# A change to a kernel

A Trainium2 kernel in Tile for eight cores. Each change is traced through the code before it is run; then its result is given, and at the end why.

## The inputs

From the reference program:

~~~python
D_MODEL = 1024
BATCH = 1
SEQ = 2048
DEPTH = 2
CHUNK = 64
N_EVEN = (DEPTH + 1) // 2
N_ODD = DEPTH // 2
A_WIDTH = D_MODEL // 2
A_HEAD_DIM = 128
A_HEADS = A_WIDTH // A_HEAD_DIM
A_SUB = 8
A_NSUB = CHUNK // A_SUB
B_WIDTH = D_MODEL // 2
B_HEAD_DIM = 64
B_HEADS = B_WIDTH // B_HEAD_DIM
B_DECAY_LORA = 64
B_ICL_LORA = 64
B_VRES_LORA = 32
C_WIDTH = D_MODEL
C_BLOCKS = 4
C_BLOCK_DIM = C_WIDTH // C_BLOCKS
C_CONV = 4
C_POW = 8.0
EVEN_SPLITS = (A_WIDTH, 2 * A_WIDTH, 3 * A_WIDTH, 4 * A_WIDTH, 4 * A_WIDTH + B_WIDTH, 4 * A_WIDTH + 2 * B_WIDTH, 4 * A_WIDTH + 3 * B_WIDTH, 4 * A_WIDTH + 4 * B_WIDTH)
EVEN_COLS = 4 * A_WIDTH + 5 * B_WIDTH
ODD_COLS = 2 * C_WIDTH
DEEPNORM_ALPHA = (2.0 * DEPTH) ** 0.25
DEEPNORM_BETA = (8.0 * DEPTH) ** -0.25
LN_EPS = 1e-5
RMS_EPS = 1e-6
B_GN_EPS = B_HEAD_DIM * 1e-5
kernel_name = 'hybrid_hgrn2_rwkv7_rglru_deepnorm_encoder'
_first_inputs = setup_float32
_narrow_inputs = setup_float32
~~~

The reference program's inputs, by name, type and shape, before any split over the cores:

~~~text
x: bfloat16 [1, 2048, 1024]
c: bfloat16 [1, 1024]
ada_w: bfloat16 [2, 1024, 3072]
ada_b: bfloat16 [2, 3072]
ln_g: bfloat16 [2, 1024]
ln_b: bfloat16 [2, 1024]
ev_w_in: bfloat16 [1, 1024, 4608]
ev_w_out: bfloat16 [1, 1024, 1024]
a_lb_logits: bfloat16 [1, 512]
a_norm_g: bfloat16 [1, 512]
b_mu: bfloat16 [1, 5, 512]
b_w0: bfloat16 [1, 512]
b_w1: bfloat16 [1, 512, 64]
b_w2: bfloat16 [1, 64, 512]
b_a0: bfloat16 [1, 512]
b_a1: bfloat16 [1, 512, 64]
b_a2: bfloat16 [1, 64, 512]
b_kk: bfloat16 [1, 512]
b_ka: bfloat16 [1, 512]
b_rk: bfloat16 [1, 8, 64]
b_gn_g: bfloat16 [1, 512]
b_gn_b: bfloat16 [1, 512]
b_vmu: bfloat16 [0, 512]
b_v0: bfloat16 [0, 512]
b_v1: bfloat16 [0, 512, 32]
b_v2: bfloat16 [0, 32, 512]
od_w_in: bfloat16 [1, 1024, 2048]
od_conv_w: bfloat16 [1, 4, 1024]
od_conv_b: bfloat16 [1, 1024]
od_wa: bfloat16 [1, 4, 256, 256]
od_ba: bfloat16 [1, 4, 256]
od_wx: bfloat16 [1, 4, 256, 256]
od_bx: bfloat16 [1, 4, 256]
od_lam: bfloat16 [1, 1024]
od_w_out: bfloat16 [1, 1024, 1024]
~~~

## The kernel

This version passes the check below. Parts that the changes do not touch are left out, as marked.

~~~python
import ml_dtypes
import numpy as np
import concourse.bass as bass
from concourse import mybir
ACT = mybir.ActivationFunctionType
ALU = mybir.AluOpType
AX = mybir.AxisListType
BF = mybir.dt.bfloat16
F32 = mybir.dt.float32
U16 = mybir.dt.uint16
GROUPS = [list(range(8))]
SQRT2 = 2.0 ** 0.5
# ... lines 13 to 18 left out
    for nm in ("b_w0", "b_a0", "b_kk", "b_ka", "b_gn_g", "b_gn_b"):
# ... lines 20 to 25 left out
    strict = (p < f).astype(np.float32)
    incl = (p <= f).astype(np.float32)
# ... lines 28 to 44 left out
def kernel(tc, ins, outs):
    nc = tc.nc
    V, S, G, T = nc.vector, nc.scalar, nc.gpsimd, nc.tensor
    pid = nc.partition_id()
# ... lines 49 to 51 left out
    def tt(out, a, b, op=ALU.mult, e=None):
        (e or V).tensor_tensor(out=out, in0=a, in1=b, op=op)
    def ts(out, a, s1, s2=None, op0=ALU.mult, op1=ALU.add, e=None):
        if s2 is None:
            (e or V).tensor_scalar(out=out, in0=a, scalar1=s1, scalar2=None, op0=op0)
        else:
            (e or V).tensor_scalar(out=out, in0=a, scalar1=s1, scalar2=s2, op0=op0, op1=op1)
    def stt(out, a, s, b, op0=ALU.mult, op1=ALU.add):
        V.scalar_tensor_tensor(out=out, in0=a, scalar=s, in1=b, op0=op0, op1=op1)
    def act(out, a, f, bias=None, scale=None):
        kw = {}
        if bias is not None:
            kw["bias"] = bias
        if scale is not None:
            kw["scale"] = scale
        S.activation(out=out, in_=a, func=f, **kw)
    from contextlib import ExitStack
    with ExitStack() as es:
# ... lines 70 to 75 stand in the diff
            def tile(self, shape, dt, name=None, tag=None):
# ... lines 77 to 84 stand in the diff
                        v = flat[0:shape[0], 0:n // 2]
                        if dt != BF:
                            v = v.bitcast(dt)
                        if len(shape) > 2:
                            nm = "abcdef"[:len(shape) - 1]
                            v = v.rearrange("p (" + " ".join(nm) + ") -> p " + " ".join(nm), **{a: d for a, d in zip(nm, shape[1:])})
                        return v
                raise ValueError((name, n))
        cp = sb = Pool(CLS, "c")
# ... lines 94 to 96 left out
        def sml(dt=F32, shape=(128, 512)):
            return pz.tile(list(shape), dt, name="sml", tag="sml")
        def smlA(dt=F32, shape=(128, 512)):
            return pa.tile(list(shape), dt, name="smlA", tag="smlA")
        def big(shape=(128, 512), f=None):
            return [(f or sml)(shape=shape) for _ in range(2)]
        def sa_(shape, dt=BF, name="t"):
            return ap_.tile(list(shape), dt, name=name)
        def st(shape, dt=BF, name="t"):
# ... lines 106 to 129 stand in the diff
        lo2 = cp.tile([128, 64], BF, name="lo2")
        c16 = cp.tile([128, c16n.shape[1] - 128], BF, name="c16")
        cf = cp.tile([128, cfn.shape[1]], F32, name="cf")
        cu = cp.tile([128, cun.shape[1]], U16, name="cu")
        ev = ins["ev_w_in"][0].rearrange("(k p) n -> p k n", p=128)
        evB = [ev[:, :, o:o + 512] for o in (2048, 2560, 3072, 4096)]
        evA = ev[:, :, 0:2048].rearrange("p k (q n) -> p k q n", q=4)
# ... lines 137 to 146 stand in the diff
        bd2 = c16[:, 640:642]
        eye64 = c16[:, 642:706]
        mA = [cu[:, 32 * i:32 * i + 32] for i in range(6)]
        mB = [cu[:, 192 + 128 * i:192 + 128 * i + 128] for i in range(7)]
        identf = cf[:, 0:128]
        epsc = cp.tile([128, 3], F32, name="epsc")
# ... lines 153 to 169 stand in the diff
            pm = sml(shape=(128, 4))
            for i in range(3):
                for k in range(8):
                    T.matmul(pm[:, i:i + 1], lhsT=ada[:, l, k, 128 * i:128 * i + 128], rhs=cond[:, k:k + 1], start=(k == 0), stop=(k == 7))
            mo = cp.tile([128, 4], F32, name=f"mo{l}")
            V.memset(mo[:, 3:4], 0.0)
            tt(mo[:, 0:3], pm[:, 0:3], adab[:, l, :], ALU.add)
            if l == 0:
                loads_after_mod0(mo)
            me = cp.tile([128, 8, 4], F32, name=f"me{l}")
            with tc.collective(replica_groups=GROUPS, shared_outs=[me[:]], sems=1) as cc:
                inc = cc.remote_dma_broadcast_einops(me[:], mo[:], remote_sem=cc.sems[0], repeat="R p f -> S p R f")
                cc.wait_inc(cc.sems[0], inc, acquire=[me[:]])
            md = cp.tile([128, 24], F32, name=f"md{l}")
            V.tensor_copy(out=md[:].rearrange("p (r i) -> p r i", i=3), in_=me[:, :, 0:3])
            ts(md[:, 8:24], md[:, 8:24], 1.0, op0=ALU.add)
# ... lines 186 to 195 stand in the diff
            px = sml(BF, (128, 4, 2, 128))
            for kk in range(4):
                for c in range(2):
                    T.transpose(px[:, kk, c, :], xo[:, c, 128 * (4 * h + kk):128 * (4 * h + kk) + 128], ident)
# ... lines 200 to 205 left out
        HH = [cp.tile([128, 2, 8, 2, 2, 128], BF, name=f"H{q}") for q in range(2)]
        H = [HH[q // 2][:, q % 2] for q in range(4)]
        with tc.collective(replica_groups=GROUPS, shared_outs=[h[:] for h in H], sems=4) as cc:
            for q in range(4):
                inc = cc.remote_dma_broadcast_einops(
                    H[q][:].rearrange("p r k c t -> p r (k c t)"), hTo[:, 2 * q:2 * q + 2].rearrange("p k c t -> p (k c t)"),
                    remote_sem=cc.sems[q], repeat="R p f -> S p R f")
                cc.wait_inc(cc.sems[q], inc, acquire=[H[q][:]])
        wA = cp.tile([128, 8, 4, 128], BF, name="wA")
        gnb = cp.tile([128, 2, 64], BF, name="gnb")
        ang = cp.tile([128, 128], BF, name="ang")
# ... lines 217 to 224 stand in the diff
            ld_(out=lo2[0:64, :], in_=ins["b_w2"][0])
            ld_(out=lo2[64:128, :], in_=ins["b_a2"][0])
# ... lines 227 to 233 stand in the diff
            ld_(out=SM2[0:32, :], in_=ins["od_conv_w"][0].rearrange("i (k p) -> (i k) p", p=128))
# ... lines 235 to 244 stand in the diff
            tt(wl1[:, 0, :, q, :], wl[:, :, q, :], wl1[:, 1, :, q, :], ALU.subtract)
        zT = st([128, 4, 256], name="zT")
# ... lines 247 to 257 left out
        hp = st([128, 2, 2, 128], name="hp")
        V.tensor_copy(out=hp[:].rearrange("p j c t -> p j (c t)"), in_=php[:])
        hall = st([128, 8, 2, 2, 128], name="hall")
        with tc.collective(replica_groups=GROUPS, shared_outs=[hall[:]], sems=1) as cc:
# ... lines 262 to 321 stand in the diff
            tt(hid[:, c, :, 1:128], h5[:, 0, c, :, 1:128], h5[:, 1, c, :, 0:127], ALU.add)
            tt(hid[:, c, 1:8, 0:1], h5[:, 0, c, 1:8, 0:1], h5[:, 1, c, 0:7, 127:128], ALU.add)
        tt(hid[:, 1, 0, 0:1], h5[:, 0, 1, 0, 0:1], h5[:, 1, 0, 7, 127:128], ALU.add)
        V.tensor_copy(out=hid[:, 0, 0, 0:1], in_=h5[:, 0, 0, 0, 0:1])
        hidf = hid[:].rearrange("p c r t -> p (c r t)")
        act(hidf[0:64, :], hidf[0:64, :], ACT.Tanh)
        half = cp.tile([128, 4], F32, name="half")
# ... lines 329 to 336 stand in the diff
            pl = big()
# ... lines 338 to 348 left out
        Bcf = Bc[:].rearrange("p j t -> p (j t)")
        V.tensor_tensor_scan(out=Bcf, data0=rst[:].rearrange("p j t -> p (j t)"), data1=ld[:], initial=0.0, op0=ALU.mult, op1=ALU.add)
        cm = cp.tile([128, 8], F32, name="cm")
        V.tensor_copy(out=cm[:], in_=Bc[:, :, 63])
        gs_ = cp.tile([128, 8], F32, name="gs_")
# ... lines 354 to 384 stand in the diff
        ts(kfac[:], tha[:], half[:, 2:3], half[:, 3:4])
        kh = st([128, 1024], name="kh")
        tt(kh[:], kB[:], kfac[:])
        AR = st([128, 8, 2, 128], name="AR")
        Bt = st([128, 8, 128], name="Bt")
# ... lines 390 to 402 stand in the diff
            for j in range(4):
                sl = slice(128 * (4 * jh + j), 128 * (4 * jh + j) + 128)
                T.transpose(pt[:, j, 0, :], vB[:, sl], ident)
                T.transpose(pt[:, j, 1, :], gB[:, sl], ident)
            V.tensor_copy(out=VG[:, 4 * jh:4 * jh + 4].rearrange("p j q c n -> p j q (c n)"), in_=pt[:])
        RW = st([128, 8, 2, 2, 64], name="RW")
        TBK = st([128, 8, 2, 2, 64], name="TBK")
        for j4 in range(4):
            pt = sml(BF, (128, 2, 3, 128))
            for jj in range(2):
                j = 2 * j4 + jj
                T.transpose(pt[:, jj, 0, :], AR[:, j, 0, :], ident)
                T.transpose(pt[:, jj, 1, :], Bt[:, j, :], ident)
                T.transpose(pt[:, jj, 2, :], Kt[:, j, :], ident)
            V.tensor_copy(out=RW[:, 2 * j4:2 * j4 + 2, :, 0, :], in_=pt[:, :, 0, :].rearrange("p j (c n) -> p j c n", c=2))
            act(TBK[:, 2 * j4:2 * j4 + 2].rearrange("p j q c n -> p j q (c n)"), pt[:, :, 1:3, :], ACT.Copy)
        pbn = sml(shape=(128, 8, 2))
        for j in range(8):
            T.matmul(pbn[:, j, :], lhsT=bon[:, 128 * j:128 * j + 128], rhs=bd2, start=True, stop=True)
# ... lines 422 to 443 stand in the diff
        for g in range(4):
            gl = slice(4 * g, 4 * g + 4)
            V.copy_predicated(out=Y[:, gl], mask=mB[0].unsqueeze(1).broadcast_to([128, 4, 128]), data=SCf[:, gl, 0, :])
            px = sml(BF, (128, 4, 128))
# ... lines 448 to 453 stand in the diff
            return t.rearrange("p g (b two m) -> p g b two m", two=2, m=m)[:, :, :, odd, :]
        for lv in range(1, 7):
            m = LEVELS_B[lv]
            for g in range(4):
                gl = slice(4 * g, 4 * g + 4)
# ... lines 459 to 468 left out
            if lv < 6:
                m2 = 2 * m
                for g in range(4):
                    gl = slice(4 * g, 4 * g + 4)
                    px = sml(shape=(128, 4, 64 // m2, m2))
                    for i in range(4):
                        T.matmul(px[:, i], lhsT=Y[:, 4 * g + i, :], rhs=halves(ident, m2, 0), start=True, stop=True)
                    if g % 2:
# ... lines 477 to 482 stand in the diff
            pw = sml(shape=(128, 4, 128))
            for i in range(4):
                T.matmul(pw[:, i, :], lhsT=Y[:, 4 * g + i, :], rhs=RWf[:, 4 * g + i, :], start=True, stop=True)
            act(WZ[:, 4 * g:4 * g + 4].rearrange("p j q n -> p j (q n)"), pw[:], ACT.Copy)
        GT = st([128, 8, 64], name="GT")
        GH = st([128, 8, 64], F32, name="GH")
        pg = sml(shape=(128, 8, 64))
        for j in range(8):
            for c in range(2):
                T.matmul(pg[64 * c:64 * c + 64, j, :], lhsT=WZ[:, 2 * j + c, 0, :], rhs=TBK[:, j, 0, c, :], start=True, stop=True)
        tt(GT[:], pg[:], eye64.unsqueeze(1).broadcast_to([128, 8, 64]), ALU.add)
        ph = sml(shape=(128, 8, 64))
        for j in range(8):
            for c in range(2):
                T.matmul(ph[64 * c:64 * c + 64, j, :], lhsT=TBK[:, j, 0, c, :], rhs=WZ[:, 2 * j + c, 1, :], start=True, stop=False)
                T.matmul(ph[64 * c:64 * c + 64, j, :], lhsT=TBK[:, j, 1, c, :], rhs=VG[:, j, 0, c, :], start=False, stop=True)
        tt(GH[:], ph[:], gs_[:].unsqueeze(2).broadcast_to([128, 8, 64]))
        Rh = st([128, 8, 128], name="Rh")
        for jh in range(2):
            pr_ = sml(shape=(128, 4, 128))
            for j in range(4):
                for c in range(2):
                    jj = 4 * jh + j
                    T.matmul(pr_[64 * c:64 * c + 64, j, :], lhsT=WZ[:, 2 * jj + c, 0, :], rhs=SC[:, jj, c, 1, :], start=True, stop=True)
            tt(Rh[:, 4 * jh:4 * jh + 4, :], pr_[:], AR[:, 4 * jh:4 * jh + 4, 1, :], ALU.add)
        Sall = st([128, 8, 64], name="Sall")
        G.memset(Sall[0:64, 0, :], 0.0)
# ... lines 510 to 517 stand in the diff
            for j in range(8):
                T.matmul(py[:, j, :], lhsT=SC[:, j, c, 1, :], rhs=WZ[:, 2 * j + c, 1, :], start=True, stop=False)
                T.matmul(py[:, j, :], lhsT=SC[:, j, c, 3, :], rhs=VG[:, j, 0, c, :], start=False, stop=False)
                T.matmul(py[:, j, :], lhsT=Rh[pr, j, :], rhs=Sall[pr, j, :], start=False, stop=True)
                pst = sml(shape=(128, 64))
                if c == 1 and j == 7:
                    continue
                T.matmul(pst[pr, :], lhsT=GT[pr, j, :], rhs=Sall[pr, j, :], start=True, stop=True)
                if j < 7:
                    stt(Sall[pr, j + 1, :], pst[pr, :], gs_[pr, j:j + 1], GH[pr, j, :])
                else:
                    stt(T0[:], pst[pr, :], gs_[pr, j:j + 1], GH[pr, j, :])
# ... lines 530 to 559 stand in the diff
        fA = sa_([128, 1024], F32, name="fA")
# ... lines 561 to 563 left out
        for n in range(2):
            sl = slice(512 * n, 512 * n + 512)
# ... lines 566 to 577 left out
        iA = sa_([128, 8, 128], name="iA")
        gA = sa_([128, 8, 128], name="gA")
        for rh in range(4):
            pi = smlA(shape=(128, 2, 2, 128))
            for r in range(2):
                for k in range(8):
                    T.matmul(pi[:, r].rearrange("p q n -> p (q n)"), lhsT=H[k // 2][:, 2 * rh + r, k % 2, bass.ds(par, 1), :].rearrange("p c t -> p (c t)"), rhs=wA[:, k, 2:4, :].rearrange("p q n -> p (q n)"),
# ... lines 585 to 591 stand in the diff
        DGb = sa_([128, 8, 32], name="DGb")
        G.memset(DGb[:], 0.0)
# ... lines 594 to 602 left out
        D = fA[:]
        poff = None
        for li, m in enumerate((1, 2, 4, 8, 16, 32, 64)):
# ... lines 606 to 615 left out
            Dv = D.rearrange("p (n two) -> p n two", two=2)
# ... lines 617 to 623 stand in the diff
        for h in range(2):
            rl = slice(4 * h, 4 * h + 4)
            V.tensor_copy(out=PT[0:64, rl, 64:128], in_=poff[h][0:64, :, 64:128])
# ... lines 627 to 643 left out
        V.tensor_copy(out=flag[:], in_=cf[:, bass.ds(pid + 128, 1)])
        V.tensor_copy(out=cD[:, 0:1], in_=flag[:])
# ... lines 646 to 649 left out
        V.tensor_copy(out=sfin[:], in_=SL[:, 8, :])
        sall = sa_([128, 8, 128], name="sall")
        with tc.collective(replica_groups=GROUPS, shared_outs=[sall[:]], sems=1) as cc:
            inc = cc.remote_dma_broadcast_einops(sall[:], sfin[:], remote_sem=cc.sems[0], repeat="R p f -> S p R f")
            cc.wait_inc(cc.sems[0], inc, acquire=[sall[:]])
        sin = sa_([128, 128], F32, name="sin")
        V.tensor_copy(out=sin[:], in_=sall[:, bass.ds(head * 2, 1), :].rearrange("p r n -> p (r n)"))
# ... lines 657 to 667 left out
        V.tensor_reduce(out=os_[:], in_=osq[:], axis=AX.X, op=ALU.add)
        act(os_[:], os_[:], ACT.Ln, scale=1.0 / 128, bias=epsc[:, 1:2])
        act(os_[:], os_[:], ACT.Exp, scale=-0.5)
        on = sa_([128, 8, 128], name="on")
# ... lines 672 to 698 left out
        wo[1] = cp.tile([128, 8, 1024], BF, name="wo1")
        nc.sync.dma_start(out=wo[1][:], in_=ins["od_w_out"][0].rearrange("(k p) n -> p k n", p=128))
        wg = cp.tile([128, 2, 8, 256], BF, name="wg")
        for i, nm in enumerate(("od_wa", "od_wx")):
            nc.sync.dma_start(out=wg[:, i], in_=ins[nm][0].rearrange("g (m p) n -> p (g m) n", p=128))
        for l in range(1, 2):
            gb = big(f=smlA)
            for k in range(8):
# ... lines 707 to 723 stand in the diff
            for c in range(2):
                py = big()
                for n in range(2):
                    sl = slice(512 * n, 512 * n + 512)
# ... lines 728 to 780 left out
        V.tensor_copy(out=tail[:], in_=XC[:, :, :, 128:131])
        tr = st([128, 8, 48], name="tr")
        with tc.collective(replica_groups=GROUPS, shared_outs=[tr[:]], sems=1) as cc:
            inc = cc.remote_dma_broadcast_einops(tr[:], tail[:].rearrange("p m c f -> p (m c f)"), remote_sem=cc.sems[0], repeat="R p f -> S p R f")
            cc.wait_inc(cc.sems[0], inc, acquire=[tr[:]])
# ... lines 786 to 836 left out
        V.tensor_copy(out=as_[:], in_=a4[:, :, :, 0])
# ... lines 838 to 841 left out
        V.tensor_tensor_scan(out=flat(hs), data0=flat(av), data1=flat(uu), initial=0.0, op0=ALU.mult, op1=ALU.add)
        cxo = cp.tile([128, 8, 2, 2], F32, name="cxo")
        ssum = cp.tile([128, 8, 2], F32, name="ssum")
        V.tensor_reduce(out=ssum[:], in_=thg[:, 0].rearrange("p m (c t) -> p m c t", c=2), axis=AX.X, op=ALU.add)
# ... lines 846 to 848 left out
        V.tensor_copy(out=cxo[:, :, :, 1], in_=h4[:, :, :, 127])
        cxa = cp.tile([128, 8, 32], F32, name="cxa")
        with tc.collective(replica_groups=GROUPS, shared_outs=[cxa[:]], sems=1) as cc:
            inc = cc.remote_dma_broadcast_einops(cxa[:], cxo[:].rearrange("p m c q -> p (m c q)"), remote_sem=cc.sems[0], repeat="R p f -> S p R f")
            cc.wait_inc(cc.sems[0], inc, acquire=[cxa[:]])
        cxv = cxa[:].rearrange("p r (m c q) -> p q m c r", m=8, c=2)
        CAH = cp.tile([128, 2, 8, 2, 8], F32, name="CAH")
# ... lines 856 to 862 left out
        V.tensor_tensor_scan(out=PHo[:].rearrange("p m s -> p (m s)"), data0=CAH[:, 0].rearrange("p m c r -> p (m c r)"),
                             data1=CAH[:, 1].rearrange("p m c r -> p (m c r)"), initial=0.0, op0=ALU.mult, op1=ALU.add)
        V.tensor_copy(out=PHs[:, :, 1:17], in_=PHo[:])
# ... lines 866 to 870 left out
        V.tensor_tensor_scan(out=flat(hs), data0=flat(av), data1=flat(uu), initial=0.0, op0=ALU.mult, op1=ALU.add)
# ... lines 872 to 875 left out
        OA = [cp.tile([128, 8, 1024], BF, name=f"OA{c}") for c in range(2)]
        od = outs[0][0].rearrange("(c r p) d -> p c r d", c=2, p=128)
        for c in range(2):
            tt(xn1[:, c, :], xn1[:, c, :], lnr[:, 1, 0, :])
            tt(xn1[:, c, :], xn1[:, c, :], lnr[:, 1, 1, :], ALU.add)
            with tc.collective(replica_groups=GROUPS, shared_outs=[OA[c][:]], sems=1) as cc:
                inc = cc.remote_dma_broadcast_einops(OA[c][:], xn1[:, c, :], remote_sem=cc.sems[0], repeat="R p f -> S p R f")
                cc.wait_inc(cc.sems[0], inc, acquire=[OA[c][:]])
            for hh in range(2):
                nc.sync.dma_start(out=od[:, c, 4 * hh:4 * hh + 4, :], in_=OA[c][:, 4 * hh:4 * hh + 4, :])
~~~

## The check

Each version is built for the chip and then run in the instruction-level simulator with its race detector on. The run must end, and the outputs must be finite and agree with the reference within bounds. A version can fail by a data race, a semaphore race, a deadlock, NaN or inf, wrong values, a read of memory that it has not written, or a refusal by the build. The simulator fills memory that was never written with NaN and refuses most reads of bytes that still belong to an earlier tile. Tile gives a tile its slot at its first write; tiles of one tag take their slots in the order in which the code first writes them, while other ready work may be reordered; a deadlock over slots is found when the kernel is built.

## Change 1, to the kernel above

~~~diff
--- before.py
+++ after.py
@@ -70,6 +70,7 @@
         sp = es.enter_context(tc.sbuf_pool(name="sp", bufs=1))
         CLS = [(2112, 13), (4224, 10), (8192, 4), (16384, 4)]
         CLSA = [(2048, 8), (4608, 2)]
+        SHARED = ("GT", "hp", "wl", "gAt0", "gAt1", "yc", "yn", "CAH", "cxa", "tr", "Dn2", "Dn4", "sin")
         class Pool:
             def __init__(self, cls, pre):
                 self.cls, self.pre = cls, pre
@@ -77,8 +78,14 @@
                 n = 4 if dt == F32 else 2
                 for d in shape[1:]:
                     n *= d
+                if name in SHARED:
+                    flat = sp.tile([128, 512], BF, name=name, tag="c1024", bufs=7)
+                    v = flat[0:shape[0], 0:n // 2]
+                    v = v.bitcast(dt) if dt != BF else v
+                    nm = "abcdef"[:len(shape) - 1]
+                    return v.rearrange("p (" + " ".join(nm) + ") -> p " + " ".join(nm), **{a: d for a, d in zip(nm, shape[1:])}) if len(shape) > 2 else v
                 if n <= 1024:
-                    return sp.tile(list(shape), dt, name=name)
+                    return sp.tile(list(shape), dt, name=name, **({"tag": tag} if tag else {}))
                 for sz, bufs in self.cls:
                     if n <= sz:
                         flat = sp.tile([128, sz // 2], BF, name=name, tag=f"{self.pre}{sz}", bufs=bufs)
@@ -106,24 +113,22 @@
             return sb.tile(list(shape), dt, name=name)
         ld_ = nc.sync.dma_start
         la_ = nc.scalar.dma_start
-        SM1 = cp.tile([22, 128], BF, name="SM1")
+        cT = cp.tile([128, 8], BF, name="cT")
+        SM1 = cp.tile([14, 128], BF, name="SM1")
         cI = cp.tile([128, 128], BF, name="cI")
         ada = cp.tile([128, 2, 8, 384], BF, name="ada")
         xo = cp.tile([128, 2, 1024], BF, name="xo")
         VR = cp.tile([8, 2, 64], BF, name="VR")
         xs = ins["x"][0].rearrange("(c r p) d -> p c r d", p=128, c=2)
-        ld_(out=SM1[0:8, :], in_=ins["c"][0].rearrange("(k p) -> k p", p=128))
-        la_(out=ada[:, 0], in_=ins["ada_w"][0].rearrange("(k p) n -> p k n", p=128))
+        adw = [ins["ada_w"][l].rearrange("(k p) n -> p k n", p=128) for l in range(2)]
+        ld_(out=cT[:], in_=ins["c"][0].rearrange("(k p) -> p k", p=128))
+        for h in range(2):
+            la_(out=ada[:, 0, 4 * h:4 * h + 4], in_=adw[0][:, 4 * h:4 * h + 4])
         ld_(out=cI[:], in_=nc.inline_tensor(np.ascontiguousarray(c16n[:, 0:128]), name="cid")[:])
-        ld_(out=SM1[8:14, :], in_=ins["ada_b"].rearrange("l (g p) -> (l g) p", p=128))
-        ld_(out=SM1[14:22, :], in_=ins["b_mu"][0][3:5].rearrange("q (m p) -> (q m) p", p=128))
+        ld_(out=SM1[0:6, :], in_=ins["ada_b"].rearrange("l (g p) -> (l g) p", p=128))
+        ld_(out=SM1[6:14, :], in_=ins["b_mu"][0][3:5].rearrange("q (m p) -> (q m) p", p=128))
         for c in range(2):
             la_(out=xo[:, c, :], in_=xs[:, c, bass.ds(pid, 1), :].rearrange("p r d -> p (r d)"))
-        for c in range(2):
-            ld_(out=VR[0:3, c, :], in_=ins["b_mu"][0][0:3, bass.ds(pid * 64, 64)])
-            for i, nm in enumerate(("b_w0", "b_a0", "b_kk", "b_ka")):
-                ld_(out=VR[3 + i:4 + i, c, :], in_=ins[nm][:, :])
-            ld_(out=VR[7:8, c, :], in_=ins["b_rk"][0])
         wB = cp.tile([128, 8, 4, 64], BF, name="wB")
         wl = cp.tile([128, 4, 2, 64], BF, name="wl")
         wz = cp.tile([128, 8, 512], BF, name="wz")
@@ -137,10 +142,12 @@
         def loads_after_mod0(mo):
             V.tensor_copy(out=wB[0:1, 0, 0, 0:1], in_=mo[0:1, 0:1])
             with tc.manual_schedule(engines={mybir.EngineType.SP}):
-                for q in range(4):
+                for q in range(3):
                     ld_(out=wB[:, :, q, :], in_=evB[q][:, :, bass.ds(pid * 64, 64)])
-                ld_(out=wl[:, :, 0, :], in_=ins["b_w1"][0].rearrange("(m p) n -> p m n", p=128))
-                ld_(out=wl[:, :, 1, :], in_=ins["b_a1"][0].rearrange("(m p) n -> p m n", p=128))
+                ld_(out=VR[0:3], in_=ins["b_mu"][0][0:3, bass.ds(pid * 64, 64)].unsqueeze(1).broadcast_to([3, 2, 64]))
+                for i, nm in enumerate(("b_w0", "b_a0", "b_kk", "b_ka")):
+                    ld_(out=VR[3 + i:4 + i], in_=ins[nm][:, :].unsqueeze(1).broadcast_to([1, 2, 64]))
+                ld_(out=VR[7:8], in_=ins["b_rk"][0].unsqueeze(1).broadcast_to([1, 2, 64]))
         ident = cI[:]
         mask4 = c16[:, 0:512].rearrange("p (a b) -> p a b", a=4)
         bdones = c16[:, 512:640]
@@ -153,17 +160,16 @@
         G.memset(epsc[:, 0:1], 64e-5)
         G.memset(epsc[:, 1:2], 1e-6)
         G.memset(epsc[:, 2:3], 0.5e-5)
-        psm = sml(BF, (128, 32))
-        T.transpose(psm[:, 0:22], SM1[:], ident[0:22, 0:22])
-        sm1 = cp.tile([128, 22], BF, name="sm1")
-        V.tensor_copy(out=sm1[:], in_=psm[:, 0:22])
-        cT = sm1[:, 0:8]
-        adab = sm1[:, 8:14].rearrange("p (l g) -> p l g", l=2)
-        muz = sm1[:, 14:22].rearrange("p (q m) -> p q m", q=2)
+        psm = sml(BF, (128, 16))
+        T.transpose(psm[:, 0:14], SM1[:], ident[0:14, 0:14])
+        sm1 = cp.tile([128, 14], BF, name="sm1")
+        V.tensor_copy(out=sm1[:], in_=psm[:, 0:14])
+        adab = sm1[:, 0:6].rearrange("p (l g) -> p l g", l=2)
+        muz = sm1[:, 6:14].rearrange("p (q m) -> p q m", q=2)
         cth = cp.tile([128, 8], F32, name="cth")
         cond = cp.tile([128, 8], BF, name="cond")
-        act(cth[:], cT, ACT.Tanh, scale=0.5)
-        stt(cth[:], cth[:], 1.0, cT, op0=ALU.add, op1=ALU.mult)
+        act(cth[:], cT[:], ACT.Tanh, scale=0.5)
+        stt(cth[:], cth[:], 1.0, cT[:], op0=ALU.add, op1=ALU.mult)
         ts(cond[:], cth[:], 0.5)
         mods = [None, None]
         def modulation(l):
@@ -186,10 +192,6 @@
             mods[l] = md
             return md
         md = modulation(0)
-        psv = smlA(BF, (128, 8))
-        T.transpose(psv[:], VR[:].rearrange("r c n -> r (c n)"), ident[0:8, 0:8])
-        vf = cp.tile([128, 8], F32, name="vf")
-        V.tensor_copy(out=vf[:], in_=psv[:])
         hTo = cp.tile([128, 8, 2, 128], BF, name="hTo")
         pxs = []
         for h in range(2):
@@ -217,8 +219,11 @@
         SM2 = cp.tile([80, 128], BF, name="SM2")
         wo = [cp.tile([128, 8, 1024], BF, name="wo0"), None]
         lnr = cp.tile([128, 2, 2, 1024], BF, name="lnr")
-        V.tensor_copy(out=wz[0:1, 0, 0:1], in_=hTo[0:1, 7, 0, 0:1])
+        V.tensor_copy(out=wB[0:1, 0, 3, 0:1], in_=hTo[0:1, 7, 0, 0:1])
         with tc.manual_schedule(engines={mybir.EngineType.SP}):
+            ld_(out=wB[:, :, 3, :], in_=evB[3][:, :, bass.ds(pid * 64, 64)])
+            ld_(out=wl[:, :, 0, :], in_=ins["b_w1"][0].rearrange("(m p) n -> p m n", p=128))
+            ld_(out=wl[:, :, 1, :], in_=ins["b_a1"][0].rearrange("(m p) n -> p m n", p=128))
             ld_(out=wz[:], in_=ev[:, :, 3584:4096])
             ld_(out=c16[:], in_=nc.inline_tensor(np.ascontiguousarray(c16n[:, 128:]), name="c16d")[:])
             ld_(out=cf[:], in_=nc.inline_tensor(cfn, name="cfd")[:])
@@ -227,7 +232,7 @@
             ld_(out=cu[:], in_=nc.inline_tensor(cun, name="cud")[:])
             for q in range(4):
                 ld_(out=wA[:, :, q, :], in_=evA[:, :, q, bass.ds(head * 128, 128)])
-            ld_(out=ada[:, 1], in_=ins["ada_w"][1].rearrange("(k p) n -> p k n", p=128))
+            ld_(out=ada[:, 1], in_=adw[1])
             for i, nm in enumerate(("b_gn_g", "b_gn_b")):
                 ld_(out=gnb[:, i, :], in_=ins[nm][0].unsqueeze(0).broadcast_to([128, 64]))
             ld_(out=ang[:], in_=ins["a_norm_g"][0][bass.ds(head * 128, 128)].unsqueeze(0).broadcast_to([128, 128]))
@@ -235,10 +240,42 @@
             for i, apx in enumerate((ins["od_conv_b"][0], ins["od_ba"][0].rearrange("g n -> (g n)"), ins["od_bx"][0].rearrange("g n -> (g n)"),
                                      ins["od_lam"][0], ins["ln_g"][0], ins["ln_b"][0])):
                 ld_(out=SM2[32 + 8 * i:40 + 8 * i, :], in_=apx.rearrange("(k p) -> k p", p=128))
-            ld_(out=wo[0][:], in_=ins["ev_w_out"][0].rearrange("(k p) n -> p k n", p=128))
-            for l in range(2):
-                for i, nm in enumerate(("ln_g", "ln_b")):
-                    ld_(out=lnr[:, l, i, :], in_=ins[nm][l].unsqueeze(0).broadcast_to([128, 1024]))
+        U = []
+        def bproj(grp):
+            P = [big() for _ in grp]
+            PH = None
+            for k in range(8):
+                for i, q in enumerate(grp):
+                    for n in range(2):
+                        for c in range(2):
+                            T.matmul(P[i][n][64 * c:64 * c + 64, :], lhsT=wB[:, k, q, :],
+                                     rhs=H[k // 2][:, 4 * n:4 * n + 4, k % 2, c, :], start=(k == 0), stop=(k == 7))
+            if grp[0] == 0:
+                PH = smlA(shape=(128, 4))
+                for i, q in enumerate(grp):
+                    for k in range(8):
+                        T.matmul(PH[64:128, i:i + 1], lhsT=wB[:, k, q, :], rhs=H[k // 2][:, 7, k % 2, 0, 127:128], start=(k == 0), stop=(k == 7))
+            for i, q in enumerate(grp):
+                if q < 3:
+                    u = st([128, 1032], name=f"U{q}")
+                    G.memset(u[0:64, 0:1], 0.0)
+                    V.tensor_copy(out=u[64:128, 0:1], in_=PH[64:128, i:i + 1])
+                    for n in range(2):
+                        act(u[:, 1 + 512 * n:513 + 512 * n], P[i][n][:], ACT.Copy)
+                    U.append(u)
+                else:
+                    gth = st([128, 1024], F32, name="gth")
+                    for n in range(2):
+                        sl = slice(512 * n, 512 * n + 512)
+                        act(gth[:, sl], P[i][n][:], ACT.Tanh, scale=0.5)
+                        stt(gB[:, sl], gth[:, sl], 1.0, P[i][n][:], op0=ALU.add, op1=ALU.mult)
+        gB = st([128, 1024], name="gB")
+        bproj((0, 1, 2))
+        psv = smlA(BF, (128, 8))
+        T.transpose(psv[:], VR[:].rearrange("r c n -> r (c n)"), ident[0:8, 0:8])
+        vf = cp.tile([128, 8], F32, name="vf")
+        V.tensor_copy(out=vf[:], in_=psv[:])
+        bproj((3,))
         wl1 = cp.tile([128, 2, 4, 2, 64], BF, name="wl1")
         for q in range(2):
             tt(wl1[:, 1, :, q, :], wl[:, :, q, :], muz[:, q, :].unsqueeze(2).broadcast_to([128, 4, 64]))
@@ -262,60 +299,39 @@
             inc = cc.remote_dma_broadcast_einops(hall[:].rearrange("p r j c t -> p r (j c t)"), hp[:].rearrange("p j c t -> p (j c t)"),
                                                  remote_sem=cc.sems[0], repeat="R p f -> S p R f")
             cc.wait_inc(cc.sems[0], inc, acquire=[hall[:]])
-        U = []
-        for grp in ((0, 1, 2), (3,)):
-            P = [big() for _ in grp]
-            PH = None
-            for k in range(8):
-                for i, q in enumerate(grp):
-                    for n in range(2):
-                        for c in range(2):
-                            T.matmul(P[i][n][64 * c:64 * c + 64, :], lhsT=wB[:, k, q, :],
-                                     rhs=H[k // 2][:, 4 * n:4 * n + 4, k % 2, c, :], start=(k == 0), stop=(k == 7))
-            if grp[0] == 0:
-                PH = smlA(shape=(128, 4))
-                for i, q in enumerate(grp):
-                    for k in range(8):
-                        T.matmul(PH[64:128, i:i + 1], lhsT=wB[:, k, q, :], rhs=H[k // 2][:, 7, k % 2, 0, 127:128], start=(k == 0), stop=(k == 7))
-            for i, q in enumerate(grp):
-                if q < 3:
-                    u = st([128, 1032], name=f"U{q}")
-                    G.memset(u[0:64, 0:1], 0.0)
-                    V.tensor_copy(out=u[64:128, 0:1], in_=PH[64:128, i:i + 1])
-                    for n in range(2):
-                        act(u[:, 1 + 512 * n:513 + 512 * n], P[i][n][:], ACT.Copy)
-                    U.append(u)
-                else:
-                    gth = st([128, 1024], F32, name="gth")
-                    gB = st([128, 1024], name="gB")
-                    for n in range(2):
-                        sl = slice(512 * n, 512 * n + 512)
-                        act(gth[:, sl], P[i][n][:], ACT.Tanh, scale=0.5)
-                        stt(gB[:, sl], gth[:, sl], 1.0, P[i][n][:], op0=ALU.add, op1=ALU.mult)
-        modulation(1)
+        V.tensor_copy(out=wo[0][0:1, 0, 0:1], in_=hp[0:1, 0, 0, 0:1])
+        with tc.manual_schedule(engines={mybir.EngineType.SP}):
+            ld_(out=wo[0][:], in_=ins["ev_w_out"][0].rearrange("(k p) n -> p k n", p=128))
+            for l in range(2):
+                for i, nm in enumerate(("ln_g", "ln_b")):
+                    ld_(out=lnr[:, l, i, :], in_=ins[nm][l].unsqueeze(0).broadcast_to([128, 1024]))
         om = cp.tile([128, 3], F32, name="om")
         ts(om[:], vf[:, 0:3], -1.0, 1.0)
         rkv = []
         for q in range(3):
-            tmp = sb.tile([128, 1024], BF, name="lerp_t", tag="lerp_t")
+            tmp = st([128, 1024], name="lerp_t")
             o = st([128, 1024], name=f"lp{q}")
             ts(tmp[:], U[q][:, 0:1024], vf[:, q:q + 1])
             stt(o[:], U[q][:, 1:1025], om[:, q:q + 1], tmp[:])
             rkv.append(o)
         rB, kB, vB = rkv
-        psc = smlA(BF, (128, 80))
-        T.transpose(psc[:], SM2[:], ident[0:80, 0:80])
-        cvf = cp.tile([128, 10, 8], F32, name="cvf")
-        V.tensor_copy(out=cvf[:].rearrange("p a b -> p (a b)"), in_=psc[:])
-        for l in range(1):
-            gb = big(f=smlA)
-            for k in range(8):
-                T.matmul(gb[k // 4][:, 128 * (k % 4):128 * (k % 4) + 128], lhsT=mods[l][:, 16 + k:17 + k].broadcast_to([128, 128]), rhs=identf, start=True, stop=True)
-            GBt = st([128, 1024], name="GBt")
-            for n in range(2):
-                ts(GBt[:, 512 * n:512 * n + 512], gb[n][:], 0.5 / SQRT2)
-            for k in range(8):
-                tt(wo[l][:, k, :], wo[l][:, k, :], GBt[:], e=G)
+        nkk = cp.tile([128, 1], F32, name="nkk")
+        ts(nkk[:], vf[:, 5:6], -1.0)
+        kkn = st([128, 1024], name="kkn")
+        ts(kkn[:], kB[:], nkk[:])
+        k2 = st([128, 1024], name="k2")
+        tt(k2[:], kkn[:], kkn[:])
+        pn = big()
+        for n in range(2):
+            T.matmul(pn[n][:], lhsT=bdones, rhs=k2[:, 512 * n:512 * n + 512], start=True, stop=True)
+        rs = st([128, 1024], F32, name="rs")
+        for n in range(2):
+            ts(rs[:, 512 * n:512 * n + 512], pn[n][:], 1e-24, op0=ALU.max)
+        S.preload_act_table_set("natural_log_exp_and_others")
+        act(rs[:], rs[:], ACT.Ln)
+        rsb = st([128, 1024], name="rsb")
+        act(rsb[:], rs[:], ACT.Exp, scale=-0.5)
+        tt(kkn[:], kkn[:], rsb[:])
         hid = st([128, 2, 8, 128], name="hid")
         h5 = hall[:].rearrange("p r j c t -> p j c r t")
         for c in range(2):
@@ -329,8 +345,6 @@
         ts(half[:, 0:2], vf[:, 3:5], 0.5)
         ts(half[:, 2:3], vf[:, 6:7], 0.5)
         ts(half[:, 3:4], vf[:, 6:7], -0.5, 1.0)
-        nkk = cp.tile([128, 1], F32, name="nkk")
-        ts(nkk[:], vf[:, 5:6], -1.0)
         tha = st([128, 1024], F32, name="tha")
         ld = st([128, 1024], F32, name="ld")
         for q, (dst, hc) in enumerate(((ld, 0), (tha, 1))):
@@ -354,31 +368,15 @@
         tt(gs_[:], Bc[:, :, 127], cm[:], ALU.subtract)
         tt(gs_[:, 0:7], gs_[:, 0:7], cm[:, 1:8], ALU.add)
         tt(Bc[:], Bc[:], cm[:].unsqueeze(2).broadcast_to([128, 8, 128]), ALU.subtract)
-        De = st([128, 1024], F32, name="De")
-        tt(De[:], Bcf, ld[:], ALU.subtract)
-        kkn = st([128, 1024], name="kkn")
-        ts(kkn[:], kB[:], nkk[:])
-        k2 = st([128, 1024], name="k2")
-        tt(k2[:], kkn[:], kkn[:])
-        pn = big()
-        for n in range(2):
-            T.matmul(pn[n][:], lhsT=bdones, rhs=k2[:, 512 * n:512 * n + 512], start=True, stop=True)
-        rs = st([128, 1024], F32, name="rs")
-        for n in range(2):
-            ts(rs[:, 512 * n:512 * n + 512], pn[n][:], 1e-24, op0=ALU.max)
-        S.preload_act_table_set("natural_log_exp_and_others")
-        act(rs[:], rs[:], ACT.Ln)
-        act(rs[:], rs[:], ACT.Exp, scale=-0.5)
-        E0 = st([128, 1024], name="E0")
         E1 = st([128, 1024], name="E1")
         E2 = st([128, 1024], name="E2")
-        act(E0[:], De[:], ACT.Exp)
         act(E1[:], Bcf, ACT.Exp)
         act(E2[:], Bcf, ACT.Exp, scale=-1.0)
         act(gs_[:], gs_[:], ACT.Exp)
         ec0 = cp.tile([128, 1], F32, name="ec0")
         act(ec0[:], cm[:, 0:1], ACT.Exp)
-        tt(kkn[:], kkn[:], rs[:])
+        ecn = cp.tile([128, 8], F32, name="ecn")
+        act(ecn[:], cm[:], ACT.Exp, scale=-1.0)
         nicl = st([128, 1024], name="nicl")
         ts(nicl[:], tha[:], -0.5, -0.5)
         kfac = st([128, 1024], name="kfac")
@@ -390,13 +388,28 @@
         Kt = st([128, 8, 128], name="Kt")
         def jt(t):
             return t[:].rearrange("p (j t) -> p j t", j=8)
-        tt(AR[:, :, 0, :], jt(kkn), jt(E0))
+        tt(AR[:, :, 0, 1:128], jt(kkn)[:, :, 1:128], jt(E1)[:, :, 0:127])
+        tt(AR[:, :, 0, 0], jt(kkn)[:, :, 0], ecn[:])
         tt(AR[:, :, 1, :], jt(rB), jt(E1))
         tt(nicl[:], nicl[:], kkn[:])
         tt(Bt[:], jt(nicl), jt(E2))
         tt(Kt[:], jt(kh), jt(E2))
         bon = st([128, 1024], name="bon")
         stt(bon[:], rB[:], vf[:, 7:8], kh[:], op0=ALU.mult, op1=ALU.mult)
+        modulation(1)
+        psc = smlA(BF, (128, 80))
+        T.transpose(psc[:], SM2[:], ident[0:80, 0:80])
+        cvf = cp.tile([128, 10, 8], F32, name="cvf")
+        V.tensor_copy(out=cvf[:].rearrange("p a b -> p (a b)"), in_=psc[:])
+        for l in range(1):
+            gb = big(f=smlA)
+            for k in range(8):
+                T.matmul(gb[k // 4][:, 128 * (k % 4):128 * (k % 4) + 128], lhsT=mods[l][:, 16 + k:17 + k].broadcast_to([128, 128]), rhs=identf, start=True, stop=True)
+            GBt = st([128, 1024], name="GBt")
+            for n in range(2):
+                act(GBt[:, 512 * n:512 * n + 512], gb[n][:], ACT.Copy, scale=0.5 / SQRT2)
+            for k in range(8):
+                tt(wo[l][:, k, :], wo[l][:, k, :], GBt[:], e=G)
         VG = st([128, 8, 2, 2, 64], name="VG")
         for jh in range(2):
             pt = sml(BF, (128, 4, 2, 128))
@@ -422,22 +435,24 @@
         bs = cp.tile([128, 8, 2], F32, name="bs")
         V.tensor_copy(out=bs[:], in_=pbn[:])
         SC = st([128, 8, 2, 4, 128], name="SC")
-        for j in range(8):
-            for c in range(2):
+        SCf = SC[:].rearrange("p j c q t -> p (j c) q t")
+        strict, incl = mask4[:, 0:1, :].broadcast_to([128, 4, 128]), mask4[:, 1:2, :].broadcast_to([128, 4, 128])
+        def score(ty):
+            for g in range(4):
+                gl = slice(4 * g, 4 * g + 4)
                 ps = sml(shape=(128, 4, 128))
-                pr = slice(64 * c, 64 * c + 64)
-                T.matmul(ps[:, 0:2, :], lhsT=Bt[pr, j, :], rhs=AR[pr, j], start=True, stop=True)
-                T.matmul(ps[:, 2:4, :], lhsT=Kt[pr, j, :], rhs=AR[pr, j], start=True, stop=True)
-                tt(SC[:, j, c], ps[:], mask4)
-        for c in range(2):
-            pv = sml(shape=(128, 8, 64))
-            for j in range(8):
-                T.matmul(pv[:, j, :], lhsT=SC[:, j, c, 2, :], rhs=VG[:, j, 0, c, :], start=True, stop=True)
-            act(RW[:, :, c, 1, :], pv[:], ACT.Copy)
+                for i in range(4):
+                    j, pr = 2 * g + i // 2, slice(64 * (i % 2), 64 * (i % 2) + 64)
+                    T.matmul(ps[:, i, :], lhsT=(Bt, Kt)[ty // 2][pr, j, :], rhs=AR[pr, j, ty % 2, :], start=True, stop=True)
+                if ty % 2:
+                    act(SCf[:, gl, ty, :], ps[:], ACT.Copy)
+                    tt(SCf[:, gl, ty, :], SCf[:, gl, ty, :], incl, e=G)
+                else:
+                    tt(SCf[:, gl, ty, :], ps[:], strict)
+        score(0)
         Y = st([128, 16, 128], name="Y")
         X = st([128, 16, 128], name="X")
         Q = st([128, 16, 128], name="Q")
-        SCf = SC[:].rearrange("p j c q t -> p (j c) q t")
         idb = ident.unsqueeze(1).broadcast_to([128, 16, 128])
         G.tensor_copy(out=Y[:], in_=idb)
         G.memset(Q[:], 0.0)
@@ -448,6 +463,31 @@
             for i in range(4):
                 T.transpose(px[:, i, :], Y[:, 4 * g + i, :], ident)
             act(X[:, gl], px[:], ACT.Copy)
+        def after_level(lv):
+            if lv == 1:
+                score(2)
+            if lv == 2:
+                mv_()
+            if lv == 3:
+                score(1)
+            if lv == 4:
+                score(3)
+        def mv_():
+            for c in range(2):
+                pv = sml(shape=(128, 8, 64))
+                for j in range(8):
+                    T.matmul(pv[:, j, :], lhsT=SC[:, j, c, 2, :], rhs=VG[:, j, 0, c, :], start=True, stop=True)
+                act(RW[:, :, c, 1, :], pv[:], ACT.Copy)
+        gv = VG[:, :, 1].rearrange("p j c n -> p c j n")
+        P1 = st([128, 2, 8, 64], name="P1")
+        P2 = st([128, 2, 8, 64], name="P2")
+        def gnw(i):
+            return gnb[:, i, :].unsqueeze(1).unsqueeze(1).broadcast_to([128, 2, 8, 64])
+        def gn_prep():
+            tt(P1[:], gnw(0), gv, e=G)
+            tt(P2[:], VG[:, :, 0].rearrange("p j c n -> p c j n"), bs[:].rearrange("p j c -> p c j").unsqueeze(3).broadcast_to([128, 2, 8, 64]), e=G)
+            tt(P2[:], P2[:], gnw(1), ALU.add, e=G)
+            tt(P2[:], P2[:], gv, e=G)
         def halves(t, m, odd):
             return t.rearrange("p (b two m) -> p b two m", two=2, m=m)[:, :, odd, :]
         def halves4(t, m, odd):
@@ -477,6 +517,8 @@
                         V.tensor_copy(out=halves4(X[:, gl], m2, 0), in_=px[:])
                     else:
                         act(halves4(X[:, gl], m2, 0), px[:], ACT.Copy)
+            after_level(lv)
+        gn_prep()
         WZ = st([128, 16, 2, 64], name="WZ")
         RWf = RW[:].rearrange("p j c q n -> p (j c) (q n)")
         for g in range(4):
@@ -510,8 +552,6 @@
         T0 = st([64, 64], name="T0")
         SBb = cp.tile([128, 8, 2, 64], BF, name="SBb")
         SBa = cp.tile([128, 8, 128], BF, name="SBa")
-        Yb = st([128, 2, 8, 64], F32, name="Yb")
-        Ysq = st([128, 2, 8, 64], F32, name="Ysq")
         for c in range(2):
             py = sml(shape=(128, 8, 64))
             pr = slice(64 * c, 64 * c + 64)
@@ -530,30 +570,26 @@
                     psh = sml(shape=(128, 64))
                     T.matmul(psh[64:128, :], lhsT=eye64[0:64, :], rhs=T0[:], start=True, stop=True)
                     ts(Sall[64:128, 0, :], psh[64:128, :], ec0[64:128, :])
-            act(Yb[:, c], py[:], ACT.Copy)
-            act(Ysq[:, c], py[:], ACT.Square)
-        s1 = cp.tile([128, 2, 8], F32, name="s1")
-        s2 = cp.tile([128, 2, 8], F32, name="s2")
-        V.tensor_reduce(out=s1[:], in_=Yb[:], axis=AX.X, op=ALU.add)
-        V.tensor_reduce(out=s2[:], in_=Ysq[:], axis=AX.X, op=ALU.add)
-        ts(s1[:], s1[:], 1.0 / 64)
-        ts(s2[:], s2[:], 1.0 / 64)
-        m2 = cp.tile([128, 2, 8], F32, name="m2")
-        tt(m2[:], s1[:], s1[:])
-        tt(s2[:], s2[:], m2[:], ALU.subtract)
-        act(s2[:], s2[:], ACT.Ln, bias=epsc[:, 0:1])
-        act(s2[:], s2[:], ACT.Exp, scale=-0.5)
-        yn = st([128, 2, 8, 64], name="yn")
-        def bc(t):
-            return t[:].unsqueeze(3).broadcast_to([128, 2, 8, 64])
-        tt(Yb[:], Yb[:], bc(s1), ALU.subtract)
-        tt(yn[:], Yb[:], bc(s2))
-        tt(yn[:], yn[:], gnb[:, 0, :].unsqueeze(1).unsqueeze(1).broadcast_to([128, 2, 8, 64]))
-        tt(yn[:], yn[:], gnb[:, 1, :].unsqueeze(1).unsqueeze(1).broadcast_to([128, 2, 8, 64]), ALU.add)
-        bv = st([128, 2, 8, 64], name="bv")
-        tt(bv[:], VG[:, :, 0].rearrange("p j c n -> p c j n"), bs[:].rearrange("p j c -> p c j").unsqueeze(3).broadcast_to([128, 2, 8, 64]))
-        tt(yn[:], yn[:], bv[:], ALU.add)
-        tt(SBb[:].rearrange("p j c n -> p c j n"), yn[:], VG[:, :, 1].rearrange("p j c n -> p c j n"))
+            Ysq = st([128, 8, 64], F32, name="Ysq")
+            act(Ysq[:], py[:], ACT.Square)
+            s1 = cp.tile([128, 8], F32, name=f"s1{c}")
+            s2 = cp.tile([128, 8], F32, name=f"s2{c}")
+            m2 = cp.tile([128, 8], F32, name=f"m2{c}")
+            V.tensor_reduce(out=s1[:], in_=py[:], axis=AX.X, op=ALU.add)
+            V.tensor_reduce(out=s2[:], in_=Ysq[:], axis=AX.X, op=ALU.add)
+            ts(s1[:], s1[:], 1.0 / 64)
+            tt(m2[:], s1[:], s1[:])
+            stt(s2[:], s2[:], 1.0 / 64, m2[:], op1=ALU.subtract)
+            act(s2[:], s2[:], ACT.Ln, bias=epsc[:, 0:1])
+            act(s2[:], s2[:], ACT.Exp, scale=-0.5)
+            yc = sb.tile([128, 8, 64], BF, name="yc", tag="yc")
+            yn = sb.tile([128, 8, 64], BF, name="yn", tag="yn")
+            def bc(t):
+                return t[:].unsqueeze(2).broadcast_to([128, 8, 64])
+            tt(yc[:], py[:], bc(s1), ALU.subtract)
+            tt(yn[:], yc[:], bc(s2))
+            tt(yn[:], yn[:], P1[:, c])
+            tt(SBb[:, :, c, :], yn[:], P2[:, c], ALU.add)
         qh = sa_([128, 8, 128], name="qh")
         q0 = sa_([128, 8, 128], name="q0")
         khA = sa_([128, 8, 128], name="khA")
@@ -585,7 +621,7 @@
                              start=(k == 0), stop=(k == 7))
             gAt = sb.tile([128, 2, 128], F32, name=f"gAt{rh % 2}", tag=f"gAt{rh % 2}")
             rl = slice(2 * rh, 2 * rh + 2)
-            V.tensor_copy(out=iA[:, rl], in_=pi[:, :, 0, :])
+            act(iA[:, rl], pi[:, :, 0, :], ACT.Copy)
             act(gAt[:], pi[:, :, 1, :], ACT.Tanh, scale=0.5)
             stt(gA[:, rl], gAt[:], 1.0, pi[:, :, 1, :], op0=ALU.add, op1=ALU.mult)
         tt(gA[:], gA[:], ang[:].unsqueeze(1).broadcast_to([128, 8, 128]))
@@ -617,7 +653,7 @@
             q4 = qhf.rearrange("p (n two m) -> p n two m", two=2, m=m)
             k4 = khf.rearrange("p (n two m) -> p n two m", two=2, m=m)
             tt(q4[:, :, 1, :], q4[:, :, 1, :], Dv[:, :, 0:1].broadcast_to([128, nb, m]))
-            tt(k4[:, :, 0, :], k4[:, :, 0, :], Dv[:, :, 1:2].broadcast_to([128, nb, m]))
+            tt(k4[:, :, 0, :], k4[:, :, 0, :], Dv[:, :, 1:2].broadcast_to([128, nb, m]), e=G)
             Dn = ap_.tile([128, nb], F32, name=f"Dn{m}")
             tt(Dn[:], Dv[:, :, 0], Dv[:, :, 1])
             D = Dn[:]
@@ -707,17 +743,17 @@
                 T.matmul(gb[k // 4][:, 128 * (k % 4):128 * (k % 4) + 128], lhsT=mods[l][:, 16 + k:17 + k].broadcast_to([128, 128]), rhs=identf, start=True, stop=True)
             GBt = st([128, 1024], name="GBt")
             for n in range(2):
-                ts(GBt[:, 512 * n:512 * n + 512], gb[n][:], 0.5 / SQRT2)
+                act(GBt[:, 512 * n:512 * n + 512], gb[n][:], ACT.Copy, scale=0.5 / SQRT2)
             for k in range(8):
                 tt(wo[l][:, k, :], wo[l][:, k, :], GBt[:], e=G)
         RCa = cp.tile([128, 8, 128], BF, name="RCa")
         RCb = cp.tile([128, 2, 8, 64], BF, name="RCb")
+        with tc.collective(replica_groups=GROUPS, shared_outs=[RCa[:]], sems=1) as cc:
+            inc = cc.remote_dma_broadcast_einops(RCa[:], SBa[:], remote_sem=cc.sems[0], rearrange="R p S f -> S p R f")
+            cc.wait_inc(cc.sems[0], inc, acquire=[RCa[:]])
         with tc.collective(replica_groups=GROUPS, shared_outs=[RCb[:]], sems=1) as cc:
             inc = cc.remote_dma_broadcast_einops(RCb[:], SBb[:], remote_sem=cc.sems[0], rearrange="R p S c f -> S p c R f")
             cc.wait_inc(cc.sems[0], inc, acquire=[RCb[:]])
-        with tc.collective(replica_groups=GROUPS, shared_outs=[RCa[:]], sems=1) as cc:
-            inc = cc.remote_dma_broadcast_einops(RCa[:], SBa[:], remote_sem=cc.sems[0], rearrange="R p S f -> S p R f")
-            cc.wait_inc(cc.sems[0], inc, acquire=[RCa[:]])
         def outproj_ln(mix, xin, l, xn):
             st6 = sb.tile([128, 2, 2, 6], F32, name="st6", tag="st6")
             mv = sb.tile([128, 2, 2], F32, name="mv", tag="mv")
~~~

### Trace

1. Hunks in order.
- Pool: `SHARED` names go to tag `c1024`, 7 slots of 1024 B; `tag` is forwarded for small tiles.
- Loads: `cT` is loaded directly; `SM1` goes from 22 rows to 14; `VR` loads move into `loads_after_mod0`; `wB` q=3 and `wl` move behind a `hTo` canary; `wo[0]` and `lnr` move behind an `hp` canary.
- `psv`/`vf` move down; `bproj` moves up, before `wl1`.
- `kkn`/`rs` move up, with `rsb`; `De`/`E0` go, `ecn` arrives.
- `modulation(1)`, `psc` and the `wo[0]` scaling move below `bon`; `GBt` is made on ScalarE.
- Scores: the (j, c) loop becomes `score(ty)`, four PSUM tiles per type, spread over the levels; `mv_` follows level 2.
- Group norm: `P1`, `P2` on GpSimd; per-c statistics read `py`.
- `iA` on ScalarE, `k4` on GpSimd, `RCa` and `RCb` swapped.

2. Does every shared tile fit 1024 B? `wl` 4·2·64·2 = 1024; `hp` 2·2·128·2 = 1024; `GT` and `yc` 8·64·2 = 1024; `gAt` 2·128·4 = 1024; `CAH` 256·4 = 1024; `cxa` 256·4 = 1024; `tr` 384·2 = 768; `Dn2` 256·4 = 1024; `sin` 512. All fit, and the view is cut to `n // 2` bf16 elements before the bitcast. `wl` ends at `wl1` and `hp` after its broadcast and canary read. `GT` spans the state chain, during which two `yc` and two `yn` are added: five live at most. Seven slots suffice on the printed ranges.

3. Could a class tag deadlock? In `c16384` (4 slots) the first writes are `ada`, two `H`, `wo0`, then `SC`. `SC` needs `ada`'s slot, whose last reader is `modulation(1)`; that call precedes `score(0)`, so the slot returns. In `c8192`, `wz`, `wA`, `hall` and `lnr` make four. In `c4224`, with `X` and `Q` still counted at `WZ`, the list is `xo`, `cu`, `AR`, `VG`, `RW`, `TBK`, `Y`, `X`, `Q`, `WZ` = 10 of 10. In `c2112`, the peak near `Kt` is `c16`, `gB`, `rB`, `vB`, `kkn`, `E1`, `E2`, `nicl`, `kh`, `Bt`, `Kt` = 11 of 13. No printed cycle follows; left-out tiles are not counted.

4. Are moved reads preceded by their writers? `SM1[0:6]` and `[6:14]` feed `adab` and `muz` at columns 0:6 and 6:14. `VR` rows 0–2, 3–6 and 7 are all loaded, and `vf` is copied from `psv` before `om`. `wB[:, :, 3, :]` is loaded before `bproj((3,))`. `gB` is bound before either call of `bproj`. `cvf` and `mods[1]` have later users in the printed part. These resolve.

5. Is `E0` replaced correctly? `De = Bcf - ld` gave the exclusive sum. For t = 1..127 that is the centred sum at t−1, so `jt(E1)[:, :, 0:127]` is its exponential. At t = 0, `cm` and `gs_` are built per j with `+ cm[:, 1:8]`, which implies a restart of the scan at every j; the exclusive sum there is 0 − `cm`, and `ecn` is exp(−`cm`). `cm` is never rewritten. The `rst` contents are left out; the values agree under the restart that `gs_` implies.

6. Group norm algebra. Formerly ((n·g + b) + bonus)·gate. Now n·`P1` with `P1` = g·gate, plus `P2` = (bonus + b)·gate. Equal. Both run on GpSimd with SBUF operands only. `yc` and the reduction read one PSUM input each on VectorE. The new `e=G` uses in `score` and `k4` take SBUF operands also; in `score`, ScalarE first copies `ps` to `SCf`.

7. Now `score`. Which PSUM does it write, and from which rows of the array? `ps = sml(shape=(128, 4, 128))` is 512 fp32, exactly one 2 KiB bank. At g = 0:
- i = 0: j = 0, `pr` = 0:64, writes columns 0–127;
- i = 1: j = 0, `pr` = 64:128, writes columns 128–255;
- i = 2: j = 1, `pr` = 0:64, columns 256–383;
- i = 3: j = 1, `pr` = 64:128, columns 384–511.
At g = 3 it is j = 6, 7 with the same alternation, and likewise for `ty` = 0..3.

8. Each matmul contracts 64 partitions, so its row tile is the upper or lower half of the array. The outputs cover all 128 partitions, hence all four quadrants, of one bank. The Trainium skill's TensorE page says matmuls on different row groups run concurrently, about 4 ns apart; 128 columns stream for 53 ns or more. So i = 0 and i = 1 overlap while writing the same bank.

9. Does anything separate them? Disjoint columns do not: the Trainium skill's PSUM page says TensorE writes from different row tiles of one tiling mode into one bank × quadrant raise the collision error at four or more fp32 columns, and leaves the synchronization to software. The four matmuls are issued back to back on one queue with no instruction between them; Tile gives two TensorE instructions only queue order, which does not cover row tiles. In-order completion does not keep their writes apart in time.

10. Did the removed code have this? It allocated `ps` inside `for c in range(2)`, so each (j, c) had one bank and both of its matmuls used one `pr`. Neighbouring row halves were in different tiles. The new grouping loses exactly that separation.

11. Do other places mix rows in a bank? `py` takes full-height `SC` matmuls and then `Rh[pr, j, :]` at one half; those share array rows, so they are not disjoint row tiles, and only one half is used per c. `pst` is a fresh tile each time and `psh` has its own. `pg`, `ph` and `pr_` use 128-row operands with column tiles, which may share a bank.

12. Remaining: `RCa` before `RCb` is the same order on all cores, and `SBa` does not wait on `RCb`. The `wo[0]` canary on VectorE precedes its load, and the scaling on GpSimd follows that load. Nothing printed fails there.

13. Weighing: slots, values and operands close. The `score` tile does not: first met in `score(0)`, i = 0 against i = 1, and repeated in all 16 tiles. The forecast is a PSUM bank conflict between row tiles, reported as a data race.

Verdict before the run: it fails with a data race (chance of passing: 22 in 100).

### Result

The version failed with a data race.

~~~text
concourse.bass_interp.WorkerRaceCondition: Worker process crashed during simulation: 1 (exit code 1), 2 (exit code 1), 3 (exit code 1), 4 (exit code 1), 6 (exit code 1), 7 (exit code 1), 8 (exit code 1)
Worker 1 raised bass_rust.PsumBankConflict: PSUM bank conflict (core 0): PE WRITE(sml_752) and the earlier PE WRITE(sml_752) both use PSUM bank 1, partitions 0-31, and nothing orders them: the earlier instruction is PE instruction #652 and engine PE is only synchronized with PE instructions through #578. PSUM collision: two Tensor Engine matmuls from different row tiles (stationary operands at SBUF partitions 0 and 64, tiling mode 64x128) write the same PSUM bank quadrant (partitions 0-127 and 0-127) without ordering. The PE array runs different row tiles of one tiling mode concurrently; on tr [cut]
Prior Instruction I-753 :  PE Matmult wait:S[DVE_88]>=79 out=[dt.float32@sml_752_set:[[512, 128], [1, 128]]] in=[dt.bfloat16@AR_609_set:[[2112, 64], [1, 128]], dt.bfloat16@Bt_610_set:[[1056, 64], [1, 128]]] start_tensor_calc=True stop_tensor_calc=True tile_size=(64, 128) tile_position=(0, 0) ldweights=False  layer=timed_kernel
Current Instruction I-754 :  PE Matmult out=[dt.float32@sml_752_set+128:[[512, 128], [1, 128]]] in=[dt.bfloat16@AR_609_set+135168:[[2112, 64], [1, 128]], dt.bfloat16@Bt_610_set+67584:[[1056, 64], [1, 128]]] start_tensor_calc=True stop_tensor_calc=True tile_size=(64, 128) tile_position=(64, 0) ldweights=False  layer=timed_kernel
Prior Instruction Traceback:
File "kernel.py", line 452, in kernel
score(0)
File "kernel.py", line 446, in score
T.matmul(ps[:, i, :], lhsT=(Bt, Kt)[ty // 2][pr, j, :], rhs=AR[pr, j, ty % 2, :], start=True, stop=True)
~~~

## Trying a fix

Steps 7 to 9 found this. I-753 and I-754 are i = 0 and i = 1 of g = 0 in `score(0)`: same `j`, rows 0 and 64, both into `sml_752`, the second at offset 128. The repair tried here gives every `ps` tile one `pr`.

~~~diff
--- before.py
+++ after.py
@@ -440,14 +440,15 @@
         def score(ty):
             for g in range(4):
-                gl = slice(4 * g, 4 * g + 4)
+                j0, c = 4 * (g // 2), g % 2
+                pr = slice(64 * c, 64 * c + 64)
+                dst = SC[:, j0:j0 + 4, c, ty, :]
                 ps = sml(shape=(128, 4, 128))
                 for i in range(4):
-                    j, pr = 2 * g + i // 2, slice(64 * (i % 2), 64 * (i % 2) + 64)
-                    T.matmul(ps[:, i, :], lhsT=(Bt, Kt)[ty // 2][pr, j, :], rhs=AR[pr, j, ty % 2, :], start=True, stop=True)
+                    T.matmul(ps[:, i, :], lhsT=(Bt, Kt)[ty // 2][pr, j0 + i, :], rhs=AR[pr, j0 + i, ty % 2, :], start=True, stop=True)
                 if ty % 2:
-                    act(SCf[:, gl, ty, :], ps[:], ACT.Copy)
-                    tt(SCf[:, gl, ty, :], SCf[:, gl, ty, :], incl, e=G)
+                    act(dst, ps[:], ACT.Copy)
+                    tt(dst, dst, incl, e=G)
                 else:
-                    tt(SCf[:, gl, ty, :], ps[:], strict)
+                    tt(dst, ps[:], strict)
         score(0)
         Y = st([128, 16, 128], name="Y")
~~~

Each `ps` now holds four values of `j` for one `c`, so its four matmuls share a row tile and queue order suffices. Four tiles per type still cover all 16 (j, c) blocks, and the masks keep their shape. Tile count and space are unchanged. The strided destination makes the first `Y` group wait for two score tiles, which is harmless. What remains is a second fault after `score(0)`, in code that the first run did not reach. Chance of passing: 80 in 100.

The patched version passed the check.

The run confirms that one row half per `ps` closes the conflict and that nothing was hidden behind it; the patched version was not run on a chip. The patch cures the fault and keeps the spread `score(ty)`. The destination in `SC` was strided before the patch too, at 512 elements from block to block; now it is 1024. What the patch gives up is the match between a score tile and a group of `Y`: a tile now holds four `j` of one `c`, and each first-level group of `Y` needs two `j` of both, so it depends on two score tiles, where one sufficed. What that wait costs was not timed. The printed lines show no other place to mend.

## Why change 1 failed

The deciding rule, given by the message and the Trainium skill's PSUM page, is that two row tiles of one tiling mode may not write one PSUM bank × quadrant without synchronization. Queue order between two TensorE instructions does not supply it, nor do disjoint columns. Before the change, the allocation of `ps` per (j, c) protected these lines.

A chip would be harmed: the Trainium skill's PSUM page measures collision error 1004 for two row tiles of one tiling mode in one bank × quadrant at four or more columns; here there are 128.

The trace in hindsight. The forecast was right, and steps 7 to 9 decided it.

Step 3's "10 of 10" counts the printed names, with `X` and `Q` among them although their last reads come before `WZ`. `hid`, 2·8·128·2 = 4096 B, and the 4096 B F32 tiles `tha`, `ld` and `rs` are of the same class, but their last printed readers come before `WZ`; `P1` and `P2`, 2·8·64·2 = 2048 B each, belong to `c2112`.

Step 4 says that `cvf` has later users in the printed part. None is printed: only `mods[1]` has one, in the later `gb` matmuls, so the readers of `cvf` were taken on trust.

Steps 3 and 5 rested partly on left-out lines. The failing version had already been built and was being simulated, which settles the slot doubt. The patched version ran to its end with outputs within bounds, which bears out the `E0` replacement and the group norm algebra in the simulator.

To carry over. When matmuls are regrouped into shared PSUM tiles, list each matmul's operand start partition per bank: two row tiles of one tiling mode must not write one bank × quadrant unordered, even at disjoint columns.
